# A change to a kernel

A Trainium2 kernel in raw Bass. Each change is traced through the code before it is run; then its result is given, and at the end why.

## The inputs

From the reference program:

~~~python
D_MODEL = 1024
BATCH = 1
SEQ = 1024
DEPTH = 2
DEC_BATCH = 1
DEC_SEQ = 32
PAST_LEN = 256
CHUNK = 64
N_AB_LAYERS = (DEPTH + 1) // 2
N_C_LAYERS = DEPTH // 2
A_WIDTH = D_MODEL // 2
B_WIDTH = D_MODEL // 2
B_GROUPS = 8
B_HEAD_DIM = B_WIDTH // B_GROUPS
GMLP_CHUNK = 128
CONV_A_WIDTH = 31
C_WIDTH = D_MODEL
CONV_C_WIDTH = 3
D_FF = 2816
CONV_F_WIDTH = 3
EPS = 1e-6
kernel_name = "hybrid_streaming_conv_gmlp_encoder_step"
_drawn_inputs = setup_inputs
def setup_inputs(seed: int = 0) -> dict:
    key = jax.random.key(seed)
    ks = jax.random.split(key, 24)
    nrm = jax.random.normal
    f32 = jnp.float32
    d = D_MODEL
    return {
        "x_prompt": nrm(ks[0], (BATCH, SEQ, d), f32),
        "x_sample": nrm(ks[1], (DEC_BATCH, DEC_SEQ, d), f32),
        "state_conv_a": 0.5 * nrm(ks[2], (N_AB_LAYERS, DEC_BATCH, CONV_A_WIDTH - 1, A_WIDTH), f32),
        "state_conv_c": nrm(ks[3], (N_C_LAYERS, DEC_BATCH, CONV_C_WIDTH - 1, C_WIDTH), f32),
        "state_ffn": nrm(ks[4], (DEPTH, DEC_BATCH, CONV_F_WIDTH - 1, D_FF), f32),
        "norm_mix": 1.0 + 0.05 * nrm(ks[5], (DEPTH, d), f32),
        "norm_ffn": 1.0 + 0.05 * nrm(ks[6], (DEPTH, d), f32),
        "norm_final": 1.0 + 0.05 * nrm(ks[7], (d,), f32),
        "w_in_ab": nrm(ks[8], (N_AB_LAYERS, d, 2 * A_WIDTH + 2 * B_WIDTH), f32) * d ** -0.5,
        "conv_a_w": nrm(ks[9], (N_AB_LAYERS, CONV_A_WIDTH, A_WIDTH), f32) * CONV_A_WIDTH ** -0.5,
        "conv_a_b": 0.02 * nrm(ks[10], (N_AB_LAYERS, A_WIDTH), f32),
        "ln_a_g": 1.0 + 0.05 * nrm(ks[11], (N_AB_LAYERS, A_WIDTH), f32),
        "ln_a_b": 0.02 * nrm(ks[12], (N_AB_LAYERS, A_WIDTH), f32),
        "ln_v_g": 1.0 + 0.05 * nrm(ks[13], (N_AB_LAYERS, B_WIDTH), f32),
        "ln_v_b": 0.02 * nrm(ks[14], (N_AB_LAYERS, B_WIDTH), f32),
        "ws_b": nrm(ks[15], (N_AB_LAYERS, B_GROUPS, GMLP_CHUNK, GMLP_CHUNK), f32) * GMLP_CHUNK ** -0.5,
        "bs_b": 1.0 + 0.05 * nrm(ks[16], (N_AB_LAYERS, B_GROUPS, GMLP_CHUNK), f32),
        "w_out_ab": nrm(ks[17], (N_AB_LAYERS, A_WIDTH + B_WIDTH, d), f32) * (A_WIDTH + B_WIDTH) ** -0.5,
        "w_in_c": nrm(ks[18], (N_C_LAYERS, d, 3 * C_WIDTH), f32) * d ** -0.5,
        "conv_c_w": nrm(ks[19], (N_C_LAYERS, CONV_C_WIDTH, C_WIDTH), f32) * CONV_C_WIDTH ** -0.5,
        "w_out_c": nrm(ks[20], (N_C_LAYERS, C_WIDTH, d), f32) * C_WIDTH ** -0.5,
        "w_up": nrm(ks[21], (DEPTH, d, 2 * D_FF), f32) * d ** -0.5,
        "conv_f_w": nrm(ks[22], (DEPTH, CONV_F_WIDTH, D_FF), f32) * CONV_F_WIDTH ** -0.5,
        "w_down": nrm(ks[23], (DEPTH, D_FF, d), f32) * D_FF ** -0.5,
    }
def setup_inputs(seed=0):
    import zlib
    import numpy as np
    out = dict(_drawn_inputs(seed))
    spreads = {}
    factors = {'conv_a_b': 2.819, 'ln_a_b': 5.895, 'ln_v_b': 3.01}
    for name, (base, spread) in spreads.items():
        noise = np.random.default_rng([zlib.crc32(name.encode()), seed]).standard_normal(out[name].shape)
        drawn = base * np.exp(spread * noise) if base else spread * noise
        out[name] = __import__('jax').numpy.asarray(drawn.astype(out[name].dtype))
    for name, factor in factors.items():
        out[name] = (out[name] * factor).astype(out[name].dtype)
    return out
~~~

## The kernel

This version passes the check below. Parts that the changes do not touch are left out, as marked.

~~~python
import numpy as np
import concourse.bass as bass
from concourse import mybir
from contextlib import ExitStack
F32 = mybir.dt.float32
F32R = mybir.dt.float32r
ALU = mybir.AluOpType
ACT = mybir.ActivationFunctionType
P = 128
D = 1024
SEQ = 1024
DEC = 32
DFF = 2816
AW = 512
TAPS_A = 31
EPS = 1e-6
KD = D // P
SAMPLE = SEQ
COLS = SEQ + DEC
CUTS = (0, 352, 704, COLS)
CH = CUTS[1]
REST = COLS - CUTS[2]
GAP = 2
GAP_COLS = COLS + GAP
ROW_TILES = 9
FF_TILES = DFF // P
FF_BLOCKS = FF_TILES // 2
SLAB = 8 * P
HA = TAPS_A - 1
A_COLS = HA + SEQ + HA + DEC
AO_COLS = A_COLS - HA
AO_SAMPLE = SEQ + HA
POOL_TAPS = 10
DVE_TAPS = TAPS_A - POOL_TAPS
LAST_TAPS = 17
_SIZES = [("gain", 5 * KD), ("conv_c_w", KD * 3), ("state_c", KD * 2), ("conv_f_w", 2 * FF_TILES * 3),
          ("state_f", 2 * FF_TILES * 2), ("conv_a_w", 4 * TAPS_A), ("conv_a_b", 4), ("ln_a_g", 4), ("ln_a_b", 4),
          ("ln_v_g", 4), ("ln_v_b", 4), ("state_a", 4 * HA)]
OFF = {}
_at = 0
for _name, _size in _SIZES:
    OFF[_name] = _at
    _at += _size
N_CONST = _at
AB_CONST = OFF["conv_a_w"]
AB_SLABS = 24
JOB_A = [0, 2, 4, 14]
JOB_V = [6, 7, 9, 11]
JOB_VT = [8, 10, 12, 13]
JOB_S = [16, 18, 20, 22]
JOB_DOWN_B = 24
JOB_DOWN_A = 32
AB_JOBS = 40
ROWS_STEP = 9
WARM_UP = 44
SPREAD_STEP = 21
FINAL_CUTS = (0, 400, 800, COLS)
# ... lines 58 to 66 stand in the diff
def final_read_before(n):
    return n // 3 - 1 if n < 6 else n - 5 if n < 11 else n - 4
KP = KD // 2
HALF = COLS // 2
PART = HALF // 2
HALF_PROMPT = SEQ - HALF
X_B11, X_T1, X_B21, X_B22, X_T2, X_T3, X_T4 = (HALF * i for i in range(7))
X_B12 = X_T1
KP_COLS = 7 * HALF
GROUPS = 7
ENTRY = KP * P
RING = 4
ROW_REST = COLS - 8 * P
C_BLOCKS = KD // 2
BLOCKS = (None, FF_BLOCKS, C_BLOCKS, FF_BLOCKS)
GATE_DONE, A21_DONE, FIRST_DONE = 3, 5, 6
FIRST = ("pair", 0, 0)
FIRST_ENTRIES, FIRST_POS = 4, 5
SIZES = {"first": (GROUPS, 4, FIRST_ENTRIES, FIRST_POS, 2), "pair": (GROUPS, 4, GROUPS, GROUPS, 2),
         "down": (8, 8, 2, 4, 2), "join": (8, 8, 4, 8, 4)}
def _units(p):
    pairs, last = (3 if p == 2 else 2), BLOCKS[p] - 1
    units = []
    for b in range(last + 1):
        units += [("pair", b, q) for q in range(pairs)]
        if b and (b < last or p == 3):
            units.append(("down", b - 1))
    return units + [("down", last) if p == 3 else ("join", last)]
UNITS = [None] + [_units(p) for p in (1, 2, 3)]
JOIN = [None] + [UNITS[p][-1] for p in (1, 2)]
def _places():
    at = [AB_JOBS, AB_JOBS - 8, AB_SLABS, 2 * AB_SLABS, AB_SLABS]
    table, starts = [None], [[0] * 5]
    for p in (1, 2, 3):
        starts.append(list(at))
        table.append({})
        for unit in UNITS[p]:
            kind = "first" if unit == FIRST else unit[0]
# ... lines 105 to 140 left out
    after = []
# ... lines 142 to 183 left out
def build(nc, x_in, slabs, consts_in, mix_in, bs_in, lnv_in, y_out, a_state, c_state, f_state, v_out):
    with ExitStack() as ctx:
# ... lines 186 to 204 left out
        r_rows, _ = place("r_rows", COLS)
        sumsq = r_rows
# ... lines 207 to 241 left out
        psum = ctx.enter_context(nc.psum_tensor("psum", [P, 8, 512], F32))
        def cst(name, at, n=1):
# ... lines 244 to 256 left out
        def final_chunk(c):
            return slice(FINAL_CUTS[c], FINAL_CUTS[c + 1])
# ... lines 259 to 261 left out
        at = GW + GAP_COLS
# ... lines 263 to 287 left out
        at = ROW_TILES * AW
# ... lines 289 to 323 left out
        SPREAD_BANKS = (6, 6, 0)
        def halves_of(bank):
            return psum[:, bank:bank + 2, 0:PART]
# ... lines 327 to 354 left out
        r_spread = sem("r_spread")
        r_ready = sem("r_ready")
# ... lines 357 to 363 left out
        act_ready = sem("act_ready")
# ... lines 365 to 395 left out
        y_ready = sem("y_ready")
# ... lines 397 to 414 left out
        def _(sp):
# ... lines 416 to 476 left out
            for c, first, end in Y_STORES:
                if (c, end - 1) in POOL_Y:
                    sp.wait_ge(y_ready_pool, POOL_Y.index((c, end - 1)) + 1)
                else:
                    sp.wait_ge(y_ready, DVE_Y.index((c, end - 1)) + 1)
                cols = final_chunk(c)
                sp.dma_start(y_out[first * P:end * P, cols].rearrange("(m p) n -> p m n", p=P),
                             x_t[:, first:end, cols]).then_inc(stored, 16)
            sp.wait_ge(stored, 16 * (3 + len(Y_STORES)))
        @block.tensor
        def _(pe):
# ... lines 488 to 493 left out
            def bank(pset, c):
                return psum[:, 3 * pset + c, 0:CUTS[c + 1] - CUTS[c]]
            def up_part(pset, slab, ks):
                last = None
                for k in ks:
                    for c in range(3):
                        cols = chunk(c)
                        last = split_product(bank(pset, c), tile_at(slab, k), hi_t[:, k, cols], lo_t[:, k, cols],
# ... lines 502 to 514 left out
            def down_tile(pset, slab, i, k, slot, n_k):
                for c in range(3):
                    cols = chunk(c)
                    last = split_product(bank(pset, c), tile_at(slab, i), ah[slot][:, cols], al[slot][:, cols],
# ... lines 519 to 527 left out
            def rms_spread(p, rest):
# ... lines 529 to 533 left out
                last.then_inc(r_spread, 1)
# ... lines 535 to 561 left out
            def mix(c):
# ... lines 563 to 565 left out
                for h in range(2):
                    g = 2 * c + h
                    rows = slice(64 * h, 64 * h + 64)
                    for n in range(8):
                        nc.tensor.matmul(psum[rows, s + n // 4, (n % 4) * P:(n % 4 + 1) * P],
                                         v_rows[:, n, 64 * g:64 * g + 64], mix_w[:, g, :],
                                         start=True, stop=True)
                    nc.tensor.matmul(psum[rows, s + 2, DEC:DEC + P], ones, mix_w[:, g, :],
                                     start=True, stop=True)
                    nc.tensor.matmul(psum[rows, s + 2, 0:DEC], v_rows[0:DEC, 8, 64 * g:64 * g + 64],
                                     mix_w[0:DEC, g, 0:DEC], start=True, stop=True)
                    last = nc.tensor.matmul(psum[rows, s + 2, DEC + P:2 * DEC + P], ones[0:DEC, :],
# ... lines 578 to 634 left out
            for m in range(KD):
                slab = slab_ready(16 + m // 2)
                banks_free(JOB_DOWN_B + m)
                for k in range(4):
                    a_statistics(m, k)
                    if m == 0:
                        pe.wait_ge(act_ready, k + 1)
# ... lines 642 to 645 left out
            for m in range(KD):
                slab = slab_ready(20 + m // 2)
                banks_free(JOB_DOWN_A + m)
                for k in range(4):
                    if m == 0:
                        pe.wait_ge(act_ready, 4 + k + 1)
# ... lines 652 to 719 left out
            def pair(p, unit):
# ... lines 721 to 732 left out
                if second:
                    pe.wait_ge(r_ready, 2 * (p + 1))
# ... lines 735 to 767 left out
            def down(p, unit):
                b = unit[1]
                for m in range(KD):
# ... lines 771 to 774 left out
                    for k in range(2):
                        if m == 0:
                            pe.wait_ge(act_ready, ACT0[p] + 2 * b + k + 1)
                        last = down_tile(m % 2, slab, m % 4 * 2 + k, k, k, 2)
                    last.then_inc(tile_done, 1)
            def join(p, unit):
                acts = ACT0[p] + 2 * unit[1] - 2
                for m in range(KD):
                    if m % 2 == 0:
                        pe.wait_ge(weights_ready, step_of(p, unit, m // 2) + 1)
                        slab = ring(p, unit, m // 2)
                    if m == 0:
                        for k in range(4):
                            pe.wait_ge(act_ready, acts + k + 1)
                            for i in range(2):
                                if k == 0:
                                    down_banks_free(p, unit, i)
                                last = down_tile(i, slab, 4 * i + k, k, k, 4)
                                if k == 3:
                                    last.then_inc(tile_done, 1)
                    elif m > 1:
                        down_banks_free(p, unit, m)
                        for k in range(4):
                            last = down_tile(m % 2, slab, m % 2 * 4 + k, k, k, 4)
                        last.then_inc(tile_done, 1)
            def stage(p):
                first_pair(p)
                for unit in UNITS[p][1:]:
                    if unit[0] == "pair":
                        pair(p, unit)
                    elif unit[0] == "join":
                        join(p, unit)
                    elif unit != LAST:
                        down(p, unit)
            stage(1)
            stage(2)
            stage(3)
            def chunk_stats(c):
                if c == 0:
                    pe.wait_ge(squares_summed, DVE_SUMS * 5)
                else:
                    pe.wait_ge(part_summed, (KD - 1) * c)
                for t, (at, rows) in enumerate(FINAL_ROWS[c]):
                    n = 4 * c + t
                    last = nc.tensor.matmul(psum[0:rows, 7, n:n + 1], sumsq[:, at:at + rows],
                                            one[:], start=True, stop=True)
                last.then_inc(stats_ready, 1)
            def chunk_spread(c):
                if c == 1:
                    pe.wait_ge(r_ready, 9)
                pe.wait_ge(r_col_ready, 5 + c)
                for t, (at, rows) in enumerate(FINAL_ROWS[c]):
                    at -= FINAL_CUTS[c]
                    last = nc.tensor.transpose(psum[:, SPREAD_BANKS[c], at:at + rows],
                                               r_col[0:rows, 4 * c + t:4 * c + t + 1].to_broadcast([rows, P]),
                                               ident[0:rows, 0:rows])
                last.then_inc(r_spread, 1)
            unit = LAST
            for c in range(3):
                cols = final_chunk(c)
                width = FINAL_CUTS[c + 1] - FINAL_CUTS[c]
                for m in range(KD):
                    if c and m == (3, 6)[c - 1]:
                        chunk_stats(c - 1)
                    if c == 1 and m == 5:
                        chunk_spread(0)
                    n = KD * c + m
                    pe.wait_ge(tile_evacuated, FINAL_EVAC + final_read_before(n))
                    if c == 0 and m in (0, 4):
                        pe.wait_ge(weights_ready, step_of(3, unit, m // 4) + 1)
                    slab = ring(3, unit, m // 4)
                    for k in range(2):
                        if n == 0:
                            pe.wait_ge(act_ready, ACT0[3] + FF_TILES - 1 + k)
                        last = split_product(psum[:, final_bank(n), 0:width], tile_at(slab, 2 * (m % 4) + k),
                                             ah[2 + k][:, cols], al[2 + k][:, cols], k == 0, k == 1)
                    last.then_inc(tile_done, 1)
            chunk_spread(1)
            chunk_stats(2)
            chunk_spread(2)
        @block.gpsimd
        def _(pool):
            nc.gpsimd.memset(ident[:], 0.0).then_inc(consts_made, 1)
            nc.gpsimd.memset(minus_half[:], -0.5).then_inc(consts_made, 1)
            nc.gpsimd.memset(one[:], 1.0)
            nc.gpsimd.memset(ones, 1.0).then_inc(consts_made, 1)
            pool.wait_ge(consts_made, 3)
            nc.gpsimd.affine_select(out=ident[:], in_=ident[:], compare_op=ALU.not_equal, fill=1.0, base=0,
                                    pattern=[[-1, P]], channel_multiplier=1).then_inc(consts_made, 1)
            def split_lo(step, slab, src):
                pool.wait_ge(weights_hi, step + 1)
                nc.gpsimd.tensor_tensor(w_lo[:, slab], src, w_hi[:, slab].bitcast(F32),
                                        ALU.subtract).then_inc(weights_ready, 1)
            def split_lo_halves(step, slab, src):
                pool.wait_ge(weights_hi, step + 1)
                a, b = slice(slab.start, slab.start + ENTRY), slice(slab.start + ENTRY, slab.stop)
                nc.gpsimd.tensor_tensor(w_lo[:, a], src[:, 0:ENTRY], w_hi[:, a].bitcast(F32), ALU.subtract)
                nc.gpsimd.tensor_tensor(w_lo[:, b], src[:, ENTRY:SLAB], w_hi[:, b].bitcast(F32),
                                        ALU.subtract).then_inc(weights_ready, 1)
            def lo(n):
                split_lo(LAST_STEP[n], plain_ring(n), raw_at(n))
            def entry_lo(p, b, q, *entries):
                for i in entries:
                    split_lo(step_of(p, ("pair", b, q), i), ring(p, ("pair", b, q), i), entry(p, b, q, i))
            def early_squares(k, p, m, parts=square, cols=slice(0, COLS)):
                pool.wait_ge(square_ready, KD * p + m + 1)
                if m > 1:
                    pool.wait_ge(early_sum, POOL_SUMS * k + m - 1)
                nc.gpsimd.tensor_tensor(sumsq[:, cols], (parts[0] if m == 1 else sumsq)[:, cols],
                                        parts[m][:, cols], ALU.add).then_inc(early_sum, 1)
            def r_of_frames(p):
                pool.wait_ge(mean_sq_ready, p + 1)
                nc.gpsimd.tensor_tensor(r_col[:, 0:ROW_TILES], mean_sq[:, 0:ROW_TILES], minus_half[:, 0:ROW_TILES],
                                        ALU.pow).then_inc(r_col_ready, 1)
            def pool_taps(c, first, end):
                for i in range(first, end):
                    if i == 0:
                        continue
                    pool.wait_ge(a_tap_product, POOL_TAPS * c + i + 1)
                    if i == 1:
                        if c >= 2:
                            pool.wait_ge(a_conv_done, 2 * (c - 1))
                        a = tap_prod[(POOL_TAPS * c) % 2]
                    else:
                        pool.wait_ge(a_pool_sum, (POOL_TAPS - 1) * c + i - 1)
                        a = pool_sum[c % 2]
                    nc.gpsimd.tensor_tensor(pool_sum[c % 2], a, tap_prod[(POOL_TAPS * c + i) % 2],
                                            ALU.add).then_inc(a_pool_sum, 1)
            def row_rstd(n):
                pool.wait_ge(var_ready, n)
# ... lines 905 to 910 stand in the diff
                    split_lo(step_of(p - 1, unit, i), ring(p - 1, unit, i), raw_at(slab_of(p - 1, unit, i)))
            def last_down(p):
                s = p - 1
                last_lo(p, 1)
                early_squares(p, p, 1, t_sq)
                last_lo(p, 2)
                early_squares(p, p, 2, t_sq)
                t4_lo(s, 0)
                early_squares(p, p, 3, t_sq)
                last_lo(p, 3)
                t4_lo(s, 1)
                entry_lo(p, 0, 0, 0, 1)
                entry_lo(p, 0, 0, 2, 3)
                if p == 1:
                    pool.wait_ge(stored, 16)
                t4_lo(s, 2)
                t4_lo(s, 3)
            def t4_lo(s, kp):
                pool.wait_ge(t_hi, 3 * (KP * s + kp) + 3)
                nc.gpsimd.tensor_tensor(xs(xs_lo, kp, X_T4), t4, xs(xs_hi, kp, X_T4).bitcast(F32),
                                        ALU.subtract).then_inc(t4_ready, 1)
            def stage(p):
                r_of_frames(p)
                for unit in UNITS[p][1:]:
                    if unit[0] == "pair":
                        entry_lo(p, unit[1], unit[2], *range(GROUPS))
                    elif unit[0] == "join":
                        last_lo(p + 1, 0)
                    else:
                        for i in range(2):
                            split_lo_halves(step_of(p, unit, i), ring(p, unit, i), raw_at(slab_of(p, unit, i)))
            def first_lo(n):
                slab = plain_ring(n)
                a, b = slice(slab.start, slab.start + ENTRY), slice(slab.start + ENTRY, slab.stop)
                pool.wait_ge(first_half_hi, n + 1)
                nc.gpsimd.tensor_tensor(w_lo[:, a], raw_half(n, 0), w_hi[:, a].bitcast(F32),
                                        ALU.subtract).then_inc(first_half_ready, 1)
                pool.wait_ge(weights_hi, n + 1)
                nc.gpsimd.tensor_tensor(w_lo[:, b], raw_half(n, 1), w_hi[:, b].bitcast(F32),
                                        ALU.subtract).then_inc(weights_ready, 1)
            first_lo(0)
            first_lo(1)
            r_of_frames(0)
            lo(2)
            for slot in range(2, 19):
                lo(slot + 1)
                for c, first, end in A_PLAN.get(slot, ()):
                    pool_taps(c, first, end)
                if slot == 10:
                    row_rstd(1)
                if slot == 16 + (ROWS_STEP + ROW_TILES) // 8:
                    row_rstd(2)
            slab = plain_ring(20)
            pool.wait_ge(weights_hi, LAST_STEP[20] + 1)
            for i in range(2):
                part = slice(slab.start + i * ENTRY, slab.start + (i + 1) * ENTRY)
                pool.wait_ge(a_normed, 2 * i + 2)
                last = nc.gpsimd.tensor_tensor(w_lo[:, part], raw_half(20, i), w_hi[:, part].bitcast(F32), ALU.subtract)
            last.then_inc(weights_ready, 1)
            for p in (1, 2, 3):
                last_down(p)
                stage(p)
            def chunk_r(c):
                pool.wait_ge(mean_sq_ready, 5 + c)
                n = slice(4 * c, 4 * c + len(FINAL_ROWS[c]))
                nc.gpsimd.tensor_tensor(r_col[:, n], mean_sq[:, n], minus_half[:, n], ALU.pow).then_inc(r_col_ready, 1)
            def chunk_y(first, end):
                for i in range(first, end):
                    c, m = POOL_Y[i]
                    cols = final_chunk(c)
                    pool.wait_ge(r_ready, 9 + c)
                    pool.wait_ge(x_scaled, i + 1)
                    nc.gpsimd.tensor_tensor(x_t[:, m, cols], x_t[:, m, cols], r_rows[:, cols],
                                            ALU.mult).then_inc(y_ready_pool, 1)
            for m in (1, 2, 3):
                early_squares(4, 4, m, end_square, final_chunk(0))
# ... lines 987 to 995 stand in the diff
                act.wait_ge(raw_loaded[raw_slot(n)], LOADED[n])
                if 2 * n >= RING:
                    act.wait_ge(tile_done, RELEASED[2 * n + 1 - RING])
                nc.scalar.activation(w_hi[:, plain_ring(n)], raw_at(n), ACT.Copy).then_inc(weights_hi, 1)
            def down_hi(p, unit, i):
                n = slab_of(p, unit, i)
                act.wait_ge(raw_loaded[raw_slot(n)], LOADED[n])
                act.wait_ge(tile_done, RELEASED[pos_of(p, unit, i) + 1 - RING])
                nc.scalar.activation(w_hi[:, ring(p, unit, i)], raw_at(n), ACT.Copy).then_inc(weights_hi, 1)
            def entry_hi(p, b, q, *entries):
                unit = ("pair", b, q)
                sums = 4 * (pair_number(p, b, q) - p)
                for i in entries:
                    act.wait_ge(tile_done, RELEASED[pos_of(p, unit, i) - RING])
                    if i in (0, 5) or unit == FIRST:
                        n = slab_of(p, unit, 1 if i == 0 or i == 1 else 0)
                        act.wait_ge(raw_loaded[raw_slot(n)], LOADED[n])
                    elif i > 1:
                        act.wait_ge(sums_ready, sums + (3, 2, 1, 0, 4)[i - 2])
                    nc.scalar.activation(w_hi[:, ring(p, unit, i)], entry(p, b, q, i),
                                         ACT.Copy).then_inc(weights_hi, 1)
            def xg_high(p, m):
                nc.scalar.activation(hi_t[:, m, :], x_t[:, m, :], ACT.Identity,
                                     scale=cst("gain", p * KD + m)).then_inc(xg_hi_ready, 1)
            def tap_products(c, first, end):
                for i in range(first, end):
                    if i == 0:
                        act.wait_ge(ab_const_loaded, 16)
                        act.wait_ge(glu_written, 4 * (c + 2))
                    n = POOL_TAPS - 1
                    used = n * c - 1 if i == 0 else n * c if i == 1 else n * c + max(1, i - 2)
                    if used > 0:
                        act.wait_ge(a_pool_sum, used)
                    k = first_pool_tap(c) + i
                    nc.scalar.activation(tap_prod[(POOL_TAPS * c + i) % 2], a_in[c][:, k:k + AO_COLS], ACT.Identity,
                                         scale=cst("conv_a_w", c * TAPS_A + k)).then_inc(a_tap_product, 1)
            def sample_products(c, first, end):
                if c >= 2:
                    act.wait_ge(a_acc_s, c - 1)
                for k in range(first, end):
# ... lines 1036 to 1038 left out
                    if k == 0:
                        nc.scalar.activation(out, src, ACT.Identity, scale=w,
                                             bias=cst("conv_a_b", c)).then_inc(s_product, 1)
                    else:
                        nc.scalar.activation(out, src, ACT.Identity, scale=w).then_inc(s_product, 1)
# ... lines 1044 to 1074 left out
            act.wait_ge(r_spread, 1)
            nc.scalar.activation(r_rows[:, 0:1024], psum[:, 6:8, :].rearrange("p a b -> p (a b)"),
                                 ACT.Copy).then_inc(r_ready, 1)
            nc.scalar.activation(r_rows[:, 1024:COLS], psum[:, 3, CH + 30:CH + 30 + ROW_REST],
                                 ACT.Copy).then_inc(r_ready, 1)
# ... lines 1080 to 1099 left out
            def v_norm():
                act.wait_ge(neg_mean_ready, 1)
                for t in reversed(range(ROW_TILES)):
                    n = P if t < 8 else DEC
                    nc.scalar.activation(v_rows[0:n, t, :], v_rows[0:n, t, :], ACT.Identity,
                                         scale=rstd[0:n, t:t + 1],
# ... lines 1106 to 1142 left out
            def a_silu(c):
                act.wait_ge(a_normed, c + 1)
                nc.scalar.activation(a_out[c], a_out[c], ACT.Silu, scale=cst("ln_a_g", c),
# ... lines 1146 to 1157 left out
            def last_down(p, read):
                for m in range(KD):
# ... lines 1160 to 1165 left out
                    nc.scalar.activation(normed_tile(xs_hi, m), x_t[:, m, :], ACT.Identity,
                                         scale=cst("gain", p * KD + m)).then_inc(xg_hi_ready, 1)
# ... lines 1168 to 1181 left out
            def make_b22(p, kp):
                if kp:
                    act.wait_ge(t_made, 3 * (KP * (p - 1) + kp) - 2)
                nc.scalar.activation(b22, half(x_t[:, 2 * kp + 1, :], 1), ACT.Identity,
                                     scale=cst("gain", p * KD + 2 * kp + 1)).then_inc(b22_made, 1)
            def make_b11(p):
                act.wait_ge(tile_done, DONE0[p])
                for kp in range(KP):
                    nc.scalar.activation(b11[kp], half(x_t[:, 2 * kp, :], 0), ACT.Identity,
                                         scale=cst("gain", p * KD + 2 * kp)).then_inc(b11_made, 1)
# ... lines 1192 to 1196 left out
            def first_pair(p):
# ... lines 1198 to 1211 left out
                act.wait_ge(r_spread, p + 1)
                nc.scalar.activation(r_rows[:, 0:1024], psum[:, 6:8, :].rearrange("p a b -> p (a b)"),
                                     ACT.Copy).then_inc(r_ready, 1)
                nc.scalar.activation(r_rows[:, 1024:COLS], psum[:, Y_BANK, 300:300 + ROW_REST],
                                     ACT.Copy).then_inc(r_ready, 1)
# ... lines 1217 to 1243 left out
            def up_free(p, unit):
# ... lines 1245 to 1247 left out
                elif p != 2:
                    act.wait_ge(act_ready, ACT0[p] + 2 * (b - 1) + q + 1)
# ... lines 1250 to 1306 left out
                before, after = neighbours(p, unit)
                b = unit[1]
                down_hi(p, unit, 1)
                if unit == LAST:
                    return
                if b == FF_BLOCKS - 2:
                    hidden_hi(p, b + 1, 0)
                if p != 2:
                    silu_gate(p, before[1], before[2])
                if after[0] == "pair":
                    entry_hi(p, after[1], after[2], 0, 1)
                else:
                    hidden_hi(p, b + 1, 1)
                    down_hi(p, after, 0)
            def join(p, unit):
                b = unit[1]
                hidden_hi(p, b, 0)
                if p != 2:
                    silu_gate(p, b, 1)
                hidden_hi(p, b, 1)
            def stage(p):
                first_pair(p)
                for unit in UNITS[p][1:]:
                    if unit[0] == "pair":
                        pair(p, unit)
                    elif unit[0] == "join":
                        join(p, unit)
                    else:
                        down(p, unit)
            last_down(1, lambda m: evacuated(JOB_DOWN_A + m))
            stage(1)
            last_down(2, lambda m: down_read(1, JOIN[1], m))
            stage(2)
            last_down(3, lambda m: down_read(2, JOIN[2], m))
            stage(3)
            def scale(c, m):
                cols = final_chunk(c)
                act.wait_ge(square_ready, KD * (4 + c) + m + 1)
                nc.scalar.activation(x_t[:, m, cols], x_t[:, m, cols], ACT.Identity,
                                     scale=cst("gain", 4 * KD + m)).then_inc(x_scaled, 1)
            def copy_r(c):
                act.wait_ge(r_spread, 5 + c)
                nc.scalar.activation(r_rows[:, final_chunk(c)], psum[:, SPREAD_BANKS[c], 0:FINAL_CUTS[c + 1] - FINAL_CUTS[c]],
                                     ACT.Copy).then_inc(r_ready, 1)
            def end_squares_of(c, m):
                cols = final_chunk(c)
                act.wait_ge(tile_evacuated, FINAL_EVAC + KD * c + m + 1)
                if c and m == 0:
                    if c == 2:
                        act.wait_ge(part_summed, KD - 1)
                    out = psum[:, SUM_BANK, 0:FINAL_CUTS[c + 1] - FINAL_CUTS[c]]
                else:
                    out = end_square[m][:, cols]
                nc.scalar.activation(out, x_t[:, m, cols], ACT.Square).then_inc(square_ready, 1)
            for m in range(KD):
                end_squares_of(0, m)
                if m >= 4:
                    scale(0, m)
            for m in range(KD):
                if m == 4:
                    copy_r(0)
                end_squares_of(1, m)
                if m < 4:
                    scale(0, m)
# ... lines 1371 to 1381 stand in the diff
                return psum[:, 3 * pset:3 * pset + 2, 0:CH]
            def rest_bank(pset, at=0, end=REST):
                return psum[:, 3 * pset + 2, at:end]
            def wide(ap):
                return ap[:, 0:CUTS[2]].rearrange("p (c n) -> p c n", c=2)
            def times_r(done, pset, out):
                dve.wait_ge(tile_done, done)
                dve.tensor_tensor(wide(out), wide_banks(pset), wide(r_rows), ALU.mult)
                dve.tensor_tensor(out[:, chunk(2)], rest_bank(pset), r_rows[:, chunk(2)],
                                  ALU.mult).then_inc(tile_evacuated, 1)
            def late_squares(k, p, m, parts=square, cols=slice(0, COLS)):
                n = DVE_SUMS * k
                dve.wait_ge(square_ready, KD * p + m + 1)
                if m > 5:
                    dve.wait_ge(squares_summed, n + m - 5)
                part = parts[4][:, cols]
                dve.tensor_tensor(part, part, parts[m][:, cols], ALU.add).then_inc(squares_summed, 1)
                if m == KD - 1:
                    dve.wait_ge(squares_summed, n + 3)
                    dve.wait_ge(early_sum, POOL_SUMS * (k + 1))
                    dve.tensor_tensor(sumsq[:, cols], sumsq[:, cols], part, ALU.add).then_inc(squares_summed, 1)
            def xg_low(m):
                dve.wait_ge(xg_hi_ready, m + 1)
                dve.scalar_tensor_tensor(lo_t[:, m, :], x_t[:, m, :], cst("gain", m),
                                         hi_t[:, m, :].bitcast(F32), ALU.mult,
                                         ALU.subtract).then_inc(xg_ready, 1)
            def add_down(done, before, pset, m, loaded=None):
                if loaded is not None:
                    dve.wait_ge(x_loaded[m], loaded)
                dve.wait_ge(tile_done, done)
                dve.wait_ge(tile_evacuated, before)
                dve.tensor_tensor(wide(x_t[:, m, :]), wide_banks(pset), wide(x_t[:, m, :]), ALU.add)
                dve.tensor_tensor(x_t[:, m, chunk(2)], rest_bank(pset), x_t[:, m, chunk(2)],
                                  ALU.add).then_inc(tile_evacuated, 1)
            def ab_add(job, m):
                add_down(job + 1, evacuated(job - 1), job % 2, m, loaded=32)
            def ff_add(p, unit, m):
# ... lines 1419 to 1504 left out
            def row_moment(seen, t, rows):
                n = P if t < 8 else DEC
                dve.bn_stats(bn[0:n, 6 * t:6 * t + 6], rows).then_inc(row_stats, 1)
# ... lines 1508 to 1528 left out
            def mixed(c):
# ... lines 1530 to 1544 left out
                dve.tensor_tensor(tmp[1], tmp[1], r_rows[:], ALU.mult).then_inc(mix_times_r, 1)
# ... lines 1546 to 1552 left out
            def b_low(c):
                dve.wait_ge(act_hi_ready, c + 1)
                low(al[c], tmp[0], ah[c]).then_inc(act_ready, 1)
            dve.wait_ge(r_ready, 2)
            dve.wait_ge(tile_evacuated, evacuated(0))
            dve.tensor_tensor(tmp[0], tmp[0], r_rows[:], ALU.mult)
# ... lines 1559 to 1612 left out
            def a_low(c):
                dve.wait_ge(act_hi_ready, 4 + c + 1)
                low(al[c][:, 0:SEQ], a_out[c][:, 0:SEQ], ah[c][:, 0:SEQ])
                low(al[c][:, SAMPLE:SAMPLE + DEC], a_out[c][:, AO_SAMPLE:AO_SAMPLE + DEC],
                    ah[c][:, SAMPLE:SAMPLE + DEC]).then_inc(act_ready, 1)
# ... lines 1618 to 1629 left out
            def sums(p, b, q, which, s1_free=None):
# ... lines 1631 to 1634 left out
                if which == 1:
                    dve.wait_ge(raw_loaded[raw_slot(u)], LOADED[u])
                    dve.wait_ge(raw_loaded[raw_slot(g)], LOADED[g])
                    if s1_free is not None:
# ... lines 1639 to 1708 left out
            def hidden_lo(p, b, q):
# ... lines 1710 to 1712 left out
                if p == 2:
                    low(al[slot][:, 0:SEQ], c_conv[q][:, 0:SEQ], ah[slot][:, 0:SEQ])
                    low(al[slot][:, SAMPLE:COLS], c_conv[q][:, SAMPLE + GAP:GAP_COLS],
                        ah[slot][:, SAMPLE:COLS]).then_inc(act_ready, 1)
                else:
                    low(al[slot], prod[q], ah[slot]).then_inc(act_ready, 1)
            def first_pair(p):
# ... lines 1720 to 1731 left out
                dve.wait_ge(r_ready, 2 * (p + 1))
                dve.wait_ge(part_copied, 3 * n + 3)
                dve.tensor_tensor(g[:, 2:2 + SEQ], g[:, 2:2 + SEQ], r_rows[:, 0:SEQ], ALU.mult).then_inc(tile_evacuated, 1)
                sample = g[:, 2 + SAMPLE + GAP:2 + GAP_COLS]
                dve.tensor_tensor(sample, sample, r_rows[:, SAMPLE:COLS], ALU.mult).then_inc(tile_evacuated, 1)
                dve.wait_ge(tile_done, group_done(p, 0, 0, FIRST_DONE))
                for i, bank in enumerate((Z_BANK, X_BANKS[0])):
                    dve.tensor_tensor(two(half(prod[0], i)), halves_of(bank), two(half(r_rows[:], i)),
# ... lines 1740 to 1748 left out
            def gate_second_half(p, b, q):
# ... lines 1750 to 1755 left out
                dve.tensor_tensor(g[:, at:at + PART], psum[:, x_bank, 0:PART], r_rows[:, HALF:HALF + PART], ALU.mult)
                dve.tensor_tensor(g[:, at + PART:2 + SEQ], psum[:, x_bank + 1, 0:split],
                                  r_rows[:, HALF + PART:SEQ], ALU.mult)
                dve.tensor_tensor(g[:, 2 + SAMPLE + GAP:2 + GAP_COLS], psum[:, x_bank + 1, split:PART],
                                  r_rows[:, SAMPLE:COLS], ALU.mult).then_inc(tile_evacuated, 1)
# ... lines 1761 to 1813 left out
            def pair(p, unit):
# ... lines 1815 to 1837 left out
                def c11():
# ... lines 1839 to 1844 left out
                    dve.tensor_tensor(g0, g0, r_rows[:, 0:HALF], ALU.mult).then_inc(gate_scaled, 1)
# ... lines 1846 to 1886 left out
                dve.tensor_tensor(up, up, r_rows[:], ALU.mult).then_inc(up_scaled, 1)
# ... lines 1888 to 1920 left out
                q = 2 if p == 2 else 1
                finish(p, b, q)
                finish_more(p, b, q, 1)
                finish_more(p, b, q, 2)
                hidden_lo(p, b, 0)
                if p != 2:
                    product(p, b, 1)
                hidden_lo(p, b, 1)
            def stage(p):
                first_pair(p)
                for unit in UNITS[p][1:]:
                    if unit[0] == "pair":
                        pair(p, unit)
                    elif unit[0] == "join":
                        join(p, unit)
                    elif unit != LAST:
                        down(p, unit)
            dve.wait_ge(const_loaded, 16)
            last_down(1, lambda m: ab_add(JOB_DOWN_A + m, m))
            stage(1)
            last_down(2, lambda m: ff_add(1, JOIN[1], m))
            stage(2)
            last_down(3, lambda m: ff_add(2, JOIN[2], m))
            stage(3)
            def chunk_add(c, m):
                cols = final_chunk(c)
                n = KD * c + m
                dve.wait_ge(tile_done, FINAL_DONE + n + 1)
                dve.wait_ge(tile_evacuated, FINAL_EVAC)
                dve.tensor_tensor(x_t[:, m, cols], psum[:, final_bank(n), 0:FINAL_CUTS[c + 1] - FINAL_CUTS[c]], x_t[:, m, cols],
                                  ALU.add).then_inc(tile_evacuated, 1)
            def chunk_mean_square(c):
                dve.wait_ge(stats_ready, 5 + c)
                rows = FINAL_ROWS[c][0][1]
                n = slice(4 * c, 4 * c + len(FINAL_ROWS[c]))
                dve.tensor_scalar(mean_sq[0:rows, n], psum[0:rows, 7, n], 1.0 / D, EPS, ALU.mult,
                                  ALU.add).then_inc(mean_sq_ready, 1)
            def chunk_y(c, first, end):
                cols = final_chunk(c)
                dve.wait_ge(r_spread, 5 + c)
                r = psum[:, SPREAD_BANKS[c], 0:FINAL_CUTS[c + 1] - FINAL_CUTS[c]]
                for m in range(first, end):
                    dve.scalar_tensor_tensor(x_t[:, m, cols], x_t[:, m, cols], cst("gain", 4 * KD + m), r,
                                             ALU.mult, ALU.mult).then_inc(y_ready, 1)
            def part_squares(c, m):
                cols = final_chunk(c)
                n = (KD - 1) * (c - 1) + m - 1
                dve.wait_ge(square_ready, KD * (4 + c) + m + 1)
                if m > 1:
                    dve.wait_ge(part_summed, n)
                total = psum[:, SUM_BANK, 0:FINAL_CUTS[c + 1] - FINAL_CUTS[c]]
                dve.tensor_tensor(total if m < KD - 1 else sumsq[:, cols], total, end_square[m][:, cols],
                                  ALU.add).then_inc(part_summed, 1)
            for m in range(KD):
                chunk_add(0, m)
                if m >= 6:
                    late_squares(4, 4, m - 1, end_square, final_chunk(0))
            for m in range(KD):
                chunk_add(1, m)
                if m == 0:
                    late_squares(4, 4, KD - 1, end_square, final_chunk(0))
                if m == 2:
                    chunk_mean_square(0)
                if m >= 2:
                    part_squares(1, m - 1)
            for m in range(KD):
                chunk_add(2, m)
                if m == 0:
                    part_squares(1, KD - 1)
                elif m >= 2:
                    part_squares(2, m - 1)
                if m == 5:
                    chunk_mean_square(1)
            part_squares(2, KD - 1)
# ... lines 1995 to 2001 stand in the diff
def _pack(inputs):
    def cols(a):
        a = np.asarray(a)
        lead = a.reshape(-1, a.shape[-1] // P, P)
        return lead.transpose(2, 1, 0).reshape(P, -1)
    i = {k: np.asarray(v) for k, v in inputs.items()}
    xt = np.zeros((D, COLS), np.float32)
    xt[:, 0:SEQ] = i["x_prompt"][0].T
    xt[:, SAMPLE:SAMPLE + DEC] = i["x_sample"][0].T
    def up(w, t):
        return w[:, t * P:(t + 1) * P].reshape(KD, P, P).transpose(1, 0, 2).reshape(P, SLAB)
    def down(w, row, n_k, s):
        n_m = 8 // n_k
        part = w[row:row + n_k * P, s * n_m * P:(s + 1) * n_m * P]
        return part.reshape(n_k, P, n_m, P).transpose(1, 2, 0, 3).reshape(P, SLAB)
    slabs = []
    w, wo = i["w_in_ab"][0], i["w_out_ab"][0]
    order = [0, 4, 1, 5, 2, 6] + [12, 13, 14, 15] + [3, 7] + [8, 9, 10, 11]
    slabs += [up(w, t) for t in order]
    slabs += [down(wo, AW, 4, s) for s in range(4)] + [down(wo, 0, 4, s) for s in range(4)]
    def up_pairs(w, t):
        even_odd = w[:, t * P:(t + 1) * P].reshape(KP, 2, P, P)
        return even_odd.transpose(2, 1, 0, 3).reshape(P, SLAB)
    def stage(p, wu, wd, rows):
        for unit in UNITS[p]:
            if unit[0] == "pair":
                first, second = rows(unit[1], unit[2])
                slabs.extend([up_pairs(wu, second), up_pairs(wu, first)])
            elif unit[0] == "join":
                slabs.extend(down(wd, 2 * (unit[1] - 1) * P, 4, s) for s in range(4))
            else:
                slabs.extend(down(wd, 2 * unit[1] * P, 2, s) for s in range(2))
    def gate_up(b, q):
        return 2 * b + q, FF_TILES + 2 * b + q
    def mixer_c(b, q):
        if q == 2:
            return 2 * b, 2 * b + 1
# ... lines 2039 to 2063 left out
def kernel(**inputs):
# ... lines 2065 to 2076 left out
    def rows(a, tiles, n):
# ... lines 2078 to 2082 left out
    a_p, a_s = rows(got["a_state"], 4, HA)
    c_p, c_s = rows(got["c_state"], KD, 2)
    f = np.asarray(got["f_state"]).reshape(P, 2, FF_TILES * 4)
    f_ps = [rows(np.ascontiguousarray(f[:, l]), FF_TILES, 2) for l in range(2)]
# ... lines 2087 to 2090 left out
~~~

## The check

Each version is built for the chip and then run in the instruction-level simulator with its race detector on. The run must end, and the outputs must be finite and agree with the reference within bounds. A version can fail by a data race, a semaphore race, a deadlock, NaN or inf, wrong values, a read of memory that it has not written, or a refusal by the build. The simulator fills memory that was never written with NaN and refuses most reads of bytes that still belong to an earlier tile.

## Change 1, to the kernel above

~~~diff
--- before.py
+++ after.py
@@ -58,9 +58,10 @@
 FINAL_ROWS = [[(FINAL_CUTS[c] + rows * t, rows) for t in range(n)] for c, (n, rows) in enumerate([(4, 100), (4, 100),
                                                                                                 (2, P)])]
 FINAL_STATS = sum(len(rows) for rows in FINAL_ROWS)
-POOL_Y = [(0, m) for m in (4, 5, 6, 7, 0, 1, 2, 3)] + [(1, m) for m in (4, 5, 6, 7)]
-DVE_Y = [(1, m) for m in (0, 1, 2, 3)] + [(2, m) for m in range(KD)]
-Y_STORES = ((0, 4, KD), (0, 0, 4), (1, 4, 6), (1, 0, 2), (1, 2, 4), (1, 6, KD), (2, 0, 4), (2, 4, KD))
+POOL_Y = [(0, m) for m in (4, 5, 6, 7, 0, 1, 2, 3)] + [(1, m) for m in (4, 5, 6, 7)] + [(2, KD - 1)]
+DVE_Y = [(1, m) for m in (0, 1, 2, 3)] + [(2, m) for m in range(KD - 1)]
+Y_STORES = ((0, 4, 6), (0, 6, KD), (0, 0, 3), (0, 3, 4), (1, 0, 2), (1, 4, 6), (1, 2, 4), (1, 6, KD), (2, 0, 4),
+            (2, 4, 7), (2, 7, KD))
 SUM_BANK = 5
 def final_bank(n):
     return n if n < 6 else (n - 6) % 5
@@ -905,6 +906,8 @@
                 nc.gpsimd.tensor_tensor(rstd, var_eps, minus_half[:, 0:ROW_TILES], ALU.pow).then_inc(rstd_ready, 1)
             def last_lo(p, i):
                 if p == 1:
+                    if i == 1:
+                        pool.wait_ge(act_ready, 8)
                     lo(20 + i)
                 else:
                     unit = JOIN[p - 1]
@@ -987,9 +990,9 @@
             chunk_r(0)
             chunk_y(0, 7)
             chunk_r(1)
-            chunk_y(7, 10)
+            chunk_y(7, 9)
             chunk_r(2)
-            chunk_y(10, 12)
+            chunk_y(9, len(POOL_Y))
         @block.scalar
         def _(act):
             def hi(n):
@@ -1371,11 +1374,12 @@
                 elif m in (5, 6):
                     scale(1, m - 1)
             for m in range(KD):
-                if m == KD - 1:
-                    copy_r(1)
                 end_squares_of(2, m)
                 if m in (2, 4):
                     scale(1, 5 + m // 2)
+            copy_r(1)
+            scale(2, KD - 1)
+            copy_r(2)
         @block.vector
         def _(dve):
             def wide_banks(pset):
@@ -1995,7 +1999,7 @@
             chunk_y(1, 0, 1)
             chunk_mean_square(2)
             chunk_y(1, 1, 4)
-            chunk_y(2, 0, KD)
+            chunk_y(2, 0, KD - 1)
 A_PLAN = {2: [(0, 0, 3)], 3: [(0, 3, 6)], 4: [(0, 6, 9)], 5: [(0, 9, 10), (1, 0, 3)], 6: [(1, 3, 6)],
           7: [(1, 6, 9)], 8: [(1, 9, 10), (2, 0, 2)], 9: [(2, 2, 6)], 10: [(2, 6, 8)], 11: [(2, 8, 10)],
           12: [(3, 0, 3)], 13: [(3, 3, 6)], 14: [(3, 6, 9)], 15: [(3, 9, 14)]}
~~~

### Trace

1. Hunks in order.
 - Constants: `POOL_Y` gains `(2, 7)` (13 entries), `DVE_Y` drops it (11 entries), and `Y_STORES` grows from 8 to 11 stores. They touch `y_ready_pool`, `y_ready`, `stored` and `x_t`.
 - Pool `last_lo`: for p == 1, i == 1 it adds `pool.wait_ge(act_ready, 8)` before `lo(21)`.
 - Pool tail: `chunk_y(7, 9)`, `chunk_r(2)`, `chunk_y(9, 13)`.
 - ACT tail: `copy_r(1)` moves behind all of `end_squares_of(2, m)`; `scale(2, 7)` and `copy_r(2)` are new. They touch `r_rows[:, 800:1056]`, PSUM bank 0, `x_scaled` and `r_ready`.
 - DVE tail: `chunk_y(2, 0, 7)` instead of 8.

2. Store waits. (0,4,6) needs index of (0,5) + 1 = 2 on `y_ready_pool`; (0,6,8) needs 4; (0,0,3) needs index 6 + 1 = 7; (0,3,4) needs 8. (1,0,2) needs `y_ready` 2; (1,4,6) needs pool 10; (1,2,4) needs `y_ready` 4; (1,6,8) needs pool 12. (2,0,4) needs `y_ready` 8; (2,4,7) needs 4 + 6 + 1 = 11; (2,7,8) needs pool 13. In (0,0,3) the producers of m = 0, 1, 2 are entries 4, 5, 6, all within 7. Every store's tiles come from one engine and lie at or below its count. Coverage is c = 0: 4-5, 6-7, 0-2, 3; c = 1: 0-1, 4-5, 2-3, 6-7; c = 2: 0-3, 4-6, 7. Nothing is missing or stored twice.

3. Do the counts exist? DVE issues `chunk_y(1,0,1)`, `(1,1,4)`, `(2,0,7)`: 1 + 3 + 7 = 11. Pool issues 7 + 2 + 4 = 13. The final wait is `16 * (3 + len(Y_STORES))` = 224, which follows the list length. It is a full total, so shared in-flight increments on `stored` cannot satisfy it early. A store with m = 1 has destination and source shapes [128, 1, n], with cols 400 or 256 wide, so shapes agree.

4. Does `x_scaled` order match `POOL_Y`? ACT scales (0,4)..(0,7), then (0,0)..(0,3), then (1,4) and (1,5) at m = 5, 6, then (1,6) and (1,7) at m = 2, 4 of the last loop, then (2,7). The thirteenth increment is (2,7), and Pool entry 12 waits `x_scaled` >= 13. They match.

5. `r_ready` for entry 12 is 9 + 2 = 11. Counts: 2 in the A/B part, 2 for each of p = 1, 2, 3 gives 8, then three `copy_r` give 9, 10, 11. ACT queue order keeps 10 for chunk 1 and 11 for chunk 2.

6. `scale(2, 7)` rewrites `x_t[:, 7, 800:1056]` in place. Prior accesses are the DVE `chunk_add(2, 7)`, covered by `tile_evacuated` >= FINAL_EVAC + 24 in `end_squares_of(2, 7)`, and the ACT Square read, covered by `square_ready` >= 8 * 6 + 8. DVE no longer writes m = 7 there, since its range ends at `KD - 1`. Pool reads only after the scale, and the store only after Pool. No unordered pair remains.

7. `copy_r(2)` writes `r_rows[:, 800:1056]`, and `sumsq = r_rows`. Could it overwrite sums still being read? `part_squares(2, 7)` writes those columns and `chunk_stats(2)` on PE reads them. The copy waits `r_spread` >= 7. That comes from `chunk_spread(2)`, which waits `r_col_ready` 7, from `chunk_r(2)`, which waits `mean_sq_ready` 7, from the DVE after `stats_ready` 7, incremented by the last statistics matmul. The chain closes through completions, not through issue order.

8. Bank 0 under `copy_r(2)`: the transposes write columns 0 to 255 and their end increments `r_spread`. The tile of n = 21 also used bank 0 ((21 - 6) % 5 = 0); its DVE read precedes `part_summed` 14, which PE waited for. No later PE write to banks 0 or 6 follows. DVE `chunk_y(2, ...)` reads bank 0 possibly at the same time as ACT. The Trainium skill's PSUM page says two engines reading one bank and quadrant at once can collide on silicon. The base kernel already allows this overlap on bank 6: `copy_r(1)` and DVE `chunk_y(1, 0, 1)` both start at `r_spread` 6 with nothing between them. That version passes this check, so overlapping read-read is evidently not reported; the exposure on bank 0 is of the same kind and remains the residual risk.

9. Deadlock in the tail. ACT finishes `end_squares_of(2, 7)` on DVE adds alone, then `copy_r(1)` waits `r_spread` 6. PE's `chunk_spread(1)` needs `r_ready` 9 (`copy_r(0)`, far earlier) and `r_col_ready` 6 from `chunk_r(1)`, which precedes `chunk_y(7, 9)`. Pool entry 7 needs `r_ready` 9 and `x_scaled` 8; entry 8 needs `r_ready` 10 and `x_scaled` 9, both available. `chunk_r(2)` then needs DVE `chunk_mean_square(2)`, behind `chunk_y(1, 0, 1)` at `r_spread` 6 and PE `chunk_stats(2)` at `part_summed` 14. The latter needs the square of (2,7), which ACT now issues before `copy_r(1)`. Finally `copy_r(2)` waits `r_spread` 7, and Pool entries 9 to 12 follow. Each arrow points backward, so there is no cycle.

10. Was the old `copy_r(1)` position guarding `end_square[7]`? Its allocation is left out. The square of (2,7) still waits the evacuation of tile 23, PE's last product, so no matmul operand can still be in use. The DVE reads of chunk 1 and chunk 2 squares use disjoint columns. The bank 5 reuse at c = 2, m = 0 keeps `part_summed` >= 7. Moving `copy_r(1)` later also delays its write to `r_rows[:, 400:800]`, whose statistics reads are already complete.

11. `act_ready` 8 in `last_lo(1, 1)`. `b_low` gives 4 and `a_low` gives 4, so 8 is reachable, on one producer engine. Could `a_low(3)` need `lo(21)`? PE uses slab 21 only at `JOB_DOWN_A` m = 2 and 3, and m = 0 before it waits `act_ready` 4 + k + 1 up to 8 on slab 20. Slab 20's lo half is issued by Pool earlier, after `a_normed` 4. `a_silu`, the hi copy and `a_low` then need ACT and DVE work; the exact interleaving is left out. Anything those queues put ahead that needed a slab 21 product would already have needed `act_ready` 8 and would have hung the base. A raw load held behind `lo(21)` is for later slabs.

12. The branch fires once: joins call `last_lo(p + 1, 0)` with p + 1 >= 2. A later count above 8 still satisfies the wait, and none is needed sooner.

13. Engine legality: the new Pool operands `x_t` and `r_rows` are SBUF. ACT reads PSUM and writes fp32 SBUF. Widths of `copy_r(2)` are 256 on both sides.

14. Weighing: no fault follows from the printed lines. The riskiest new access is the `copy_r(2)` write over `sumsq` columns, closed by `act.wait_ge(r_spread, 5 + c)` and the chain of step 7. The forecast is that the version passes, with small doubt left for omitted lines and the shared read of bank 0.

Verdict before the run: it passes the check (chance of passing: 90 in 100).

### Result

The version failed with a data race.

~~~text
PsumBankConflict: PSUM bank conflict (core 0): DVE READ(psum) and the earlier Activation READ(psum) both use PSUM bank 6, partitions 0-31, and nothing orders them: the earlier instruction is Activation instruction #1139 and engine DVE is only synchronized with Activation instructions through #1138.
Prior Instruction I-20879 : ACT Activation wait:S[r_spread]>=6 out=[dt.float32@r_rows_57_set+400:[[1056, 128], [1, 400]]] in=[dt.float32@psum_set+3072:[[4096, 128], [1, 400]], 0, 1, 0] func=ActivationFunctionType.Copy  update:S[r_ready]++1
Current Instruction I-24911 : DVE TensorScalarPtr wait:S[r_spread]>=6 out=[dt.float32@x_49_set+400:[[8448, 128], [1, 400]]] in=[dt.float32@x_49_set+400:[[8448, 128], [1, 400]], dt.float32@const_59_set+32:[[300, 128], [1, 1]], dt.float32@psum_set+3072:[[4096, 128], [1, 400]]] op0=AluOpType.mult reverse0=False op1=AluOpType.mult reverse1=False apply_transpose=False is_tensor_scalar_addr=False is_scalar_tensor_tensor=True is_tensor_tensor_scan=False negate_second_output=False  update:S[y_ready]++1
~~~

## Trying a fix

The message pairs `copy_r(1)` on ACT (#1139, `r_spread` >= 6) with DVE `chunk_y(1, 0, 1)`, two readers of bank 6. DVE knows ACT only through #1138, which the printed order makes the square of (2, 7). Before the change, `copy_r(1)` stood ahead of that square. `part_squares(2, KD - 1)` waits for it before `chunk_y(1, 0, 1)`, so the base was ordered, contrary to step 8. Moving `copy_r(1)` behind the loop removed that order. The added `copy_r(2)` has the same gap on bank 0 against DVE `chunk_y(2, 0, KD - 1)`. DVE must wait for the copy of its chunk: `r_ready` 10 for c = 1 and 11 for c = 2. A wait in `chunk_y` covers both and keeps the new ACT order, where moving `copy_r(1)` back would leave bank 0 open.

~~~diff
--- before.py
+++ after.py
@@ -1963,4 +1963,5 @@
                 cols = final_chunk(c)
                 dve.wait_ge(r_spread, 5 + c)
+                dve.wait_ge(r_ready, 9 + c)
                 r = psum[:, SPREAD_BANKS[c], 0:FINAL_CUTS[c + 1] - FINAL_CUTS[c]]
                 for m in range(first, end):
~~~

Each DVE read of bank 6 or 0 now follows the ACT copy of that bank, whose increment comes at completion. `copy_r(1)` needs only `r_spread` 6, from before `chunk_y(1, 0, 1)` on DVE. `copy_r(2)` needs `chunk_mean_square(2)`, which stands ahead of `chunk_y(2, 0, KD - 1)`, so no cycle appears. ACT alone raises `r_ready` in order, so later increments do not race. The remaining doubt is a second fault in the tail that the first one hid. Chance of passing: 92 in 100.

The patched version passed the check.

The run confirms that the one wait clears the message; bank 0 was never reported or tested alone, and the patched version was not run on a chip. It cures the fault by real order, giving up the overlap of each copy with `chunk_y`. Transposing the same values into a second bank, for ACT alone, should also keep the reads apart. "Each DVE read of bank 6 or 0" is too wide: `chunk_add` reads bank 0 earlier. It holds for `chunk_y`.

## Why change 1 failed

The rule, from the message and the Trainium skill's PSUM page: ScalarE and VectorE may not access one PSUM bank and quadrant unordered, and two reads count. Before the change, ACT's FIFO and DVE's `square_ready` wait kept the reads apart. A chip would be harmed if they overlap: the page measures this pairing raising `PSUM_COLLISION` and mostly returning wrong data. This kernel on a chip is not run.

The trace in hindsight. Step 8 had the right pair and the right rule, then dismissed both with "The base kernel already allows this overlap on bank 6 ... with nothing between them". It looked only at the two `r_spread` waits and not at what DVE had waited for just before. From this the step inferred that overlapping reads are "evidently not reported". Step 14's "no fault follows from the printed lines" rests on that and is false too.

Step 10 asked what the old position guarded, but tested `end_square[7]`, bank 5 and the `r_rows` columns, never bank 6. The removed lines `if m == KD - 1:` and `copy_r(1)`, set beside DVE's tail order, show the lost edge.

Step 9 itself noted that the square of (2,7) now precedes `copy_r(1)`, and used this only against deadlock. The bank 0 exposure of step 8 follows from the code as a second fault of the same kind, though no run reported it. The patched version orders it with the same wait. The recounted values 11, 13, 224 and `r_ready` 9 to 11 hold.

To carry over. When an instruction moves behind one whose semaphore another engine waits on, list every access that the wait also covered through queue order. Check PSUM reads against reads per bank and quadrant, since ACT and DVE reads of one bank and quadrant conflict too when nothing orders them.
